# A change to a kernel

A Trainium2 kernel in raw Bass. Each change is traced through the code before it is run; then its result is given, and at the end why.

## The inputs

From the reference program:

~~~python
D_MODEL = 1024
BATCH = 1
SEQ = 256
DEPTH = 2
N_MIXERS = 4
RMS_EPS = 1e-6
D_FF = ((8 * D_MODEL // 3 + 255) // 256) * 256
DA_HEAD_DIM = 64
DA_HEADS = D_MODEL // (2 * DA_HEAD_DIM)
DA_QBLOCK = 128
RT_HEADS = 4
RT_KEY_DIM = D_MODEL // RT_HEADS
RT_VAL_DIM = 2 * RT_KEY_DIM
RT_CHUNK = 128
SG_WIDTH = 3 * D_MODEL
SG_GROUPS = 8
SG_CHUNK = 128
LRU_WIDTH = ((4 * D_MODEL // 3 + 255) // 256) * 256
LRU_BLOCK = 128
LRU_BLOCKS = LRU_WIDTH // LRU_BLOCK
CONV_WIDTH = 4
RG_C = 8.0
DEPTH_2 = 1
CHUNK = 64
N_PAST_CHUNKS = 8
BAND = (N_PAST_CHUNKS + 1) * CHUNK
ATT_HEADS = 8
ATT_HEAD_DIM = 64
ATT_WIDTH = ATT_HEADS * ATT_HEAD_DIM
MAX_REL = 256
N_REL = 2 * MAX_REL + 1
DN_HEADS = 4
DN_HEAD_DIM = 128
DN_WIDTH = DN_HEADS * DN_HEAD_DIM
CONV_K = 4
D_FF_2 = 4 * D_MODEL
EPS = 1e-6
SPLITS = [ATT_WIDTH, 2 * ATT_WIDTH, 3 * ATT_WIDTH,
          3 * ATT_WIDTH + 3 * DN_WIDTH,
          3 * ATT_WIDTH + 4 * DN_WIDTH,
          3 * ATT_WIDTH + 4 * DN_WIDTH + DN_HEADS]
def setup_inputs(seed=0):
    out = dict(first_inputs(seed))
    for name, value in second_inputs(seed + 1).items():
        if name != "x":
            out[name + "_2"] = value
    return out
def setup_inputs(seed=0):
    import zlib
    import numpy as np
    out = dict(_drawn_inputs(seed))
    spreads = {}
    factors = {'ffn1_norm': 2.981,
     'ffn2_norm': 4.856,
     'da_q_gain': 2.907,
     'da_k_gain': 2.851,
     'da_subln': 3.195,
     'rt_subln': 32.218,
     'att_q_gain_2': 3.797,
     'att_k_gain_2': 3.771,
     'att_out_gain_2': 21.867,
     'dn_out_gain_2': 32.512,
     'rel_bias_2': 7.787,
     'dn_a_log_2': 5.125,
     'ffn_norm_gain_2': 8.0}
    for name, (base, spread) in spreads.items():
        noise = np.random.default_rng([zlib.crc32(name.encode()), seed]).standard_normal(out[name].shape)
        drawn = base * np.exp(spread * noise) if base else spread * noise
        out[name] = __import__('jax').numpy.asarray(drawn.astype(out[name].dtype))
    for name, factor in factors.items():
        out[name] = (out[name] * factor).astype(out[name].dtype)
    return out
~~~

## The kernel

This version passes the check below. Parts that the changes do not touch are left out, as marked.

~~~python
from contextlib import ExitStack
import numpy as np
import concourse.bass as bass
from concourse import mybir
ALU = mybir.AluOpType
ACT = mybir.ActivationFunctionType
AX_X = mybir.AxisListType.X
F32 = mybir.dt.float32
F32R = mybir.dt.float32r
P = 128
T = 256
D = 1024
KD = D // P
EPS = 1e-6
RING = 3
# ... lines 16 to 23 left out
DN_H, DN_D, CONV_K = 4, 128, 4
# ... lines 25 to 28 left out
C_IDENT = 0
# ... lines 30 to 59 left out
def first_then_second_block(nc, A, out):
    ctx = ExitStack()
    with ctx:
        def sb(name, shape, dt=F32):
            return ctx.enter_context(nc.sbuf_tensor(name, shape, dt))
        def sem(name):
            return ctx.enter_context(nc.semaphore(name))
# ... lines 67 to 74 left out
        with nc.sbuf_tensor("relu", [P, 2, 512], F32) as relu:
# ... lines 76 to 84 left out
        with nc.sbuf_tensor("room_r", [P, 2 * 6144], F32R) as room_r:
            pass
        room = sb("room", [P, 2 * 6144])
        rstd_row = room[:, 2 * 6144 - T:2 * 6144]
# ... lines 89 to 94 left out
        rstd = sb("rstd", [P, 2])
# ... lines 96 to 116 left out
        da_proj, at = carve(0, 2, 3072)
        prob, at = carve(at, 2, 2, 384)
        prob1, at = carve(at, 384)
        mixed, at = carve(at, 2, 384)
        mixT, at = carve(at, 384)
        head_out, at = carve(at, 2, P)
        da_lam, at = carve(at, 4, DA_DH)
        lam_prod, at = carve(at, 2, DA_DH)
        subln, at = carve(at, P)
        rt_g, at = carve(2 * 4 * D, 2, RT_H * RT_DV)
# ... lines 127 to 143 left out
        mx_row, at = carve(2 * 3 * 512 - T, T)
        mx_gate, at = carve(at, 2, 512)
        mx_att, at = carve(at, 3, 2, 512)
        free = at
        conv_in, at = carve(at, 12, CONV_K - 1 + T)
        conv_v, at = carve(at, 4, T)
# ... lines 150 to 173 left out
        dn_val = room[:, free:free + 512]
        dn_kcT = room[:, free + 2560:free + 3072].rearrange("p (h n) -> p h n", h=4)
        dn_state = xg[:, 0, 0:512]
        dn_vnew = [square[:, 0:512], room[:, free + 2048:free + 2560]]
# ... lines 178 to 201 left out
        bank = [ctx.enter_context(nc.psum_tensor(f"bank{i}", [P, 512], F32)) for i in range(8)]
        ident = table[:, C_IDENT:C_IDENT + P]
# ... lines 204 to 214 left out
        gain_ready = sem("gain_ready")
# ... lines 216 to 221 left out
        rstd_ready = sem("rstd_ready")
        pool_chain = sem("pool_chain")
# ... lines 224 to 230 stand in the diff
        gate_ready = sem("gate_ready")
        act_ready = sem("act_ready")
# ... lines 233 to 352 left out
        first = {}
        total = 0
        PHASES = [("ffn0", FFN_BLOCKS), ("da_in", 12), ("da_out", 4), ("ffn1", FFN_BLOCKS),
                  ("ffn2", FFN_BLOCKS), ("rt_in", 24), ("rt_out", 8), ("ffn3", FFN_BLOCKS),
# ... lines 357 to 363 left out
        NORM_OF = {"ffn0": 0, "da_in": 1, "ffn1": 2, "ffn2": 3, "rt_in": 4, "ffn3": 5, "mix_in": 6, "ff2": 7}
        SCALES = {0: 1, 2: 2, 3: 3, 5: 5, 7: 6}
        RT_TURNED = 3 * FFC
        MX_TURNED = 4 * FFC + 4
        WHOLE = [0, FFC, 2 * FFC, 3 * FFC + 4, MX_TURNED + 3]
        def piece(tensor, q):
            return tensor[:, q % 2, (q // 2) * 512:(q // 2) * 512 + 512]
        def gain_of(g, k):
# ... lines 372 to 377 stand in the diff
                    if a not in ("da_in", "rt_in", "mix_in")]
        level = [table[:, C_LEVEL + n * CHUNK:C_LEVEL + n * CHUNK + CHUNK].unsqueeze(1).to_broadcast([P, 8, CHUNK])
                 for n in range(LEVELS)]
        cum = table[:, C_CUM:C_CUM + P]
        last_row = table[:, C_LAST:C_LAST + P]
        sum_mask = table[:, C_OWN_CUM:C_OWN_CUM + CHUNK].unsqueeze(1).to_broadcast([P, 8, CHUNK])
        own_idents = table[:, C_OWN_IDENT:C_OWN_IDENT + CHUNK].unsqueeze(1).to_broadcast([P, 8, CHUNK])
        def quarter(ap, b):
            return ap[:, 4 * b:4 * b + 4, :]
        def wide(ap):
# ... lines 388 to 393 stand in the diff
            def claim(n, turns):
                sp.wait_ge(lo_ready, n + 1 + RING * turns)
            def load_in_pair(n, w, j, c, turns=0):
                claim(n, turns)
                rows = w.rearrange("(j k p) n -> j p k n", k=4, p=P)[j]
                dst = raw[:, n % RING, :].rearrange("p (k h n) -> p k h n", k=4, h=2)
                for h in range(2):
                    sp.dma_start(dst[:, :, h, :], rows[:, :, bass.ds(c * 256 + h * FF, 256)])\
                        .then_inc(raw_full[n % RING], 16)
            def load_in(n, w, j, col, turns=0):
                claim(n, turns)
                rows = w.rearrange("(j k p) n -> j p k n", k=4, p=P)[j]
                dst = raw[:, n % RING, :].rearrange("p (k n) -> p k n", k=4)
                for h in range(2):
                    sp.dma_start(dst[:, 2 * h:2 * h + 2, :], rows[:, 2 * h:2 * h + 2, bass.ds(col, 512)])\
# ... lines 409 to 414 left out
            def load_first_half(kh):
                rows = ffn_weights[0][0].rearrange("(j k p) n -> j p k n", k=4, p=P)[0]
                dst = raw[:, 0, :].rearrange("p (k h n) -> p k h n", k=4, h=2)
                ks = slice(2 * kh, 2 * kh + 2)
                for h in range(2):
                    sp.dma_start(dst[:, ks, h, :], rows[:, ks, h * FF:h * FF + 256])\
# ... lines 421 to 454 left out
            def load_da():
# ... lines 456 to 459 left out
                sp.dma_start(da_lam[:, :, :], A["da_lambda"][0].partition_broadcast(P)).then_inc(da_small, 16)
                sp.dma_start(subln[:, :], A["da_subln"][0].partition_broadcast(P)).then_inc(da_small, 16)
                sp.dma_start(bias[:, :, :].rearrange("p h n -> p (h n)"), A["c_alibi"]).then_inc(bias_full, 16)
            def load_mix():
                w = A["w_in_2"][0].rearrange("(k p) n -> p k n", p=P)
                sp.dma_start(tail_w[:, :, :], w[:, :, 3584:3592]).then_inc(mx_small, 16)
                for dst, src in ((a_log, A["dn_a_log_2"][0]), (dt_bias, A["dn_dt_bias_2"][0])):
                    sp.dma_start(dst[:, :], src.partition_broadcast(P)).then_inc(mx_small, 16)
# ... lines 468 to 482 left out
            ffn(1, first["ffn1"])
            ffn(2, first["ffn2"])
# ... lines 485 to 487 left out
            ffn(3, first["ffn3"])
# ... lines 489 to 494 left out
        def _(act):
            def split(n, turns=0):
# ... lines 497 to 503 stand in the diff
                    if 2 * g + t:
                        act.wait_ge(ss_ready, 2 * g + t)
                    act.activation(square[:, :], x[:, t, :], ACT.Square, accum_out=sumsq[:, t:t + 1])\
                        .then_inc(ss_ready, 1)
                def split_half(n, kh):
                    act.wait_ge(raw_full[n] if n or kh else raw_half, 32)
                    at = slice(kh * 1024, kh * 1024 + 1024)
                    act.activation(w_hi[:, n, at], raw[:, n, at], ACT.Copy).then_inc(hi_ready if kh else hi_half, 1)
                def hi(half):
                    for k in range(4 * half, 4 * half + 4):
                        act.wait_ge(xt_psum, 4 * g + 2 * half + k % 2 + 1)
                        if k % 4 >= 2:
                            act.wait_ge(xt_lo_ready, 8 * g + k - 1)
                        act.activation(xT_hi[:, k, :], turned_x(k), ACT.Copy, scale=gain_of(g, k)).then_inc(xt_hi_ready, 1)
                if g == 0:
                    act.wait_ge(gain_ready, 1)
                    hi(0)
                    split_half(0, 0)
                    hi(1)
                    split_half(0, 1)
                    split_half(1, 0)
                    split_half(1, 1)
                    for q in range(4):
                        act.wait_ge(x_full[q], 16)
                    squares(0)
                    squares(1)
                    return
                act.wait_ge(gain_ready, 2)
                hi(0)
# ... lines 533 to 538 stand in the diff
                act.activation(dst, bank[at + b][:, T:2 * T], ACT.Copy).then_inc(cross_ready, 1)
            def ffn(f, n0):
                cb = FFC * f
                def silu(c, i=0, at=4):
                    for b in range(4):
                        if b == 2 and (c or f):
                            act.wait_ge(ht_lo_ready, cb + c + i)
                        if b == 3:
                            act.wait_ge(gate_ready, cb + c + 1 + i)
                            act.activation(relu[:, 0, :], relu[:, 1, :], ACT.Silu).then_inc(act_ready, 1)
                            used(act, n0 + (1 if c == 0 else 3), i)
                            act.activation(hid[:, 0, T:2 * T], bank[at + 3][:, T:2 * T], ACT.Copy)\
                                .then_inc(cross_ready, 1)
                        else:
                            dst = (relu, relu, hid)[b][:, 0, b % 2 * T:b % 2 * T + T]
                            cross_terms(b, at, 3 * (WHOLE[f] + c) + b + 1 + 3 * i, dst)
                def turn(c, i=0, at=0):
                    act.wait_ge(hid_ready, 2 * (cb + c + 1) + 2 * i)
# ... lines 557 to 569 stand in the diff
                    split(n0 + 4, turns=i)
                    split(n0 + 5, turns=i)
                    silu(1, i)
# ... lines 573 to 581 left out
            def ff2(n0):
                def take(c, n_j1, i=0, turns=0, at=4):
                    for b in range(4):
                        dst = relu[:, b // 2, b % 2 * T:b % 2 * T + T]
                        if c and b == 0:
                            act.wait_ge(ht_lo_ready, 44 + 2 * c + 2 * i)
                        if b < 3:
                            cross_terms(b, at, 3 * (WHOLE[4] + c) + b + 1 + 3 * i, dst)
                        else:
                            used(act, n_j1, turns)
                            act.activation(dst, bank[at + 3][:, T:2 * T], ACT.Copy).then_inc(cross_ready, 1)
                def turn(c, n, b, i=0, turns=0):
                    act.wait_ge(hid_ready, 88 + 4 * c + 2 * b + 2 + 4 * i)
                    used(act, n + b, turns)
                    act.activation(flat(hT_hi[:, 2 * b:2 * b + 2, :]), relu[:, b, :], ACT.Copy).then_inc(ht_hi_ready, 1)
# ... lines 597 to 612 left out
            def read_chunk(n0, m0, m, dst, func=ACT.Copy, pair=None):
                for t in range(2):
                    if t == 0:
                        act.wait_ge(proj_done, m0 + m + 1)
                        if m0 + m == 0:
                            act.wait_ge(rstd_ready, NORM_OF["da_in"] + 1)
                    else:
                        used(act, n0 + 2 * m + 1)
                    src = bank[(m % 3 if pair is None else pair) * 2 + t]
                    act.activation(dst[:, t, :], src[:, :], func, scale=rstd[:, t:t + 1])\
                        .then_inc(proj_read, 1)
            def da():
# ... lines 625 to 647 left out
                def turned_mix(h):
# ... lines 649 to 651 left out
                    act.activation(mixT[:, :], bank[4][:, 0:384], ACT.Copy).then_inc(da_mixT, 1)
# ... lines 653 to 661 left out
                def turned_out(h):
                    act.wait_ge(da_oT_psum, h + 1)
                    act.activation(da_oT[h][0], bank[4][:, 0:T], ACT.Copy).then_inc(da_oT_hi, 1)
# ... lines 665 to 716 left out
            def rt():
                n0, n1 = first["rt_in"], first["rt_out"]
                def turned_y(h):
                    dst, _, at = rt_yT[h]
                    for t in range(2):
                        act.wait_ge(yT_psum, 2 * h + t + 1)
                        act.activation(dst[:, at:at + 4, t * P:t * P + P], by_four(bank[(6 if h else 0) + t][:, :]),
                                       ACT.Copy).then_inc(yT_hi, 1)
# ... lines 725 to 730 left out
                for m in range(12):
                    if m:
                        split(n0 + 2 * m + 2)
                    if m >= 8:
                        act.wait_ge(rt_decayed, 2 * (m - 8) + 2)
                        act.activation(rt_att_hi[:, m % 2, :], rt_att[:, m % 2, :], ACT.Copy).then_inc(rt_att_hi_ready, 1)
# ... lines 737 to 750 left out
                    if m == 4:
                        act.wait_ge(rstd_ready, NORM_OF["rt_in"] + 1)
                    read_chunk(n0, 2, m, rt_chunk[m - 4], ACT.Silu if m >= 8 else ACT.Copy, rt_pair[m])
# ... lines 754 to 768 left out
            def mix():
                n0, n1 = first["mix_in"], first["mix_out"]
                def tap(s):
                    act.wait_ge(mx_conv_in, s + 1)
                    for k in range(4):
                        c = 4 * s + k
                        act.activation(conv_out[s][:, k, :], conv_in[:, c, 0:T], ACT.Copy, scale=conv_w[:, c:c + 1])\
# ... lines 776 to 779 left out
                def tokens(s):
                    for t in range(2):
                        act.wait_ge(mx_tok_psum, 2 * s + t + 1)
                        act.activation(flat(quarter(dn_tok[s], t)), bank[6 + t][:, :], ACT.Copy)\
# ... lines 784 to 796 left out
                def turned_probabilities(h):
# ... lines 798 to 800 left out
                    act.activation(probT, bank[2][:, 0:384], ACT.Copy).then_inc(mx_PT, 1)
                def turned_output(p, b):
                    for t in range(2):
                        act.wait_ge(yT_psum, 8 + 2 * p + t + 1)
                        act.activation(xT_hi[:, 4 * p:4 * p + 4, t * P:t * P + P], by_four(bank[b + t][:, :]), ACT.Copy)\
                            .then_inc(yT_hi, 1)
# ... lines 807 to 813 stand in the diff
                    .then_inc(mx_small, 16)
                act.dma_start(dn_gain, A["dn_out_gain_2"][0].partition_broadcast(P)).then_inc(mx_small, 16)
                act.dma_start(out_gain, A["att_out_gain_2"][0].partition_broadcast(P)).then_inc(mx_small, 16)
                dst = [mx_att[:, m, :, :] for m in range(3)] + [mx_gate]
                def read(m):
                    read_chunk(n0, 11, m, dst[m - 3], ACT.Silu if m == 6 else ACT.Copy, mx_pair[m])
                def cross(m):
                    for b in range(4):
# ... lines 822 to 824 left out
                            cross_terms(b, m % 2 * 4, 3 * (MX_TURNED + m) + b + 1, cross_room[b])
                        else:
                            used(act, n0 + 2 * m + 1)
# ... lines 828 to 835 stand in the diff
                split(n0 + 4)
                act.wait_ge(mx_convw_psum, 1)
                act.activation(conv_w[:, :], bank[0][:, 0:48], ACT.Copy).then_inc(mx_convw, 1)
# ... lines 839 to 848 left out
                act.activation(tail_row, bank[6][0:8, 0:T], ACT.Copy).then_inc(mx_tail_sb, 1)
                split(n0 + 8)
                tap(2)
                act.wait_ge(rstd_ready, NORM_OF["mix_in"] + 1)
                act.wait_ge(mx_tail, 2)
                for t in range(2):
                    act.activation(tail_ab[:, t, :], bank[6][:, t * 8:t * 8 + 8], ACT.Copy, scale=rstd[:, t:t + 1])\
# ... lines 856 to 892 left out
                for c in range(2):
                    act.wait_ge(mx_aT_psum, 2 * c + 1)
                    act.activation(flat(qT[:, 2 * c:2 * c + 2, :]), bank[2 - 2 * c][:, :], ACT.Copy, scale=att_gain[:, 0:1])\
                        .then_inc(mx_aq, 1)
                for s in range(2):
                    for t in range(2):
                        act.wait_ge(mx_back_psum, 2 * s + t + 1)
                        act.activation((dn_qhT, dn_khT)[s][:, :, t * P:t * P + P], by_four(bank[4 + s * 2 + t][:, :]),
                                       ACT.Copy).then_inc(mx_back, 1)
# ... lines 902 to 904 left out
                for n in range(1, LEVELS):
                    act.wait_ge(mx_Y, n)
                    act.activation(flat(dn_Y), bank[4][:, :], ACT.Copy).then_inc(mx_Ysb, 1)
# ... lines 908 to 915 left out
                act.activation(dn_XT_whole[first_half, :, second_half], by_pair(bank[5][first_half, :]), ACT.Copy,
# ... lines 917 to 919 left out
                for t in range(2):
                    act.activation(relu[:, 0, :], att_y[:, t, :], ACT.Square, accum_out=head_ss[:, t:t + 1])\
# ... lines 922 to 924 left out
                act.activation(dn_val, bank[5][:, :], ACT.Copy).then_inc(mx_valsb, 1)
# ... lines 926 to 937 left out
            act.dma_start(ident, A["c_table"][:, C_IDENT:C_IDENT + P]).then_inc(table_full, 16)
# ... lines 939 to 942 left out
            act.wait_ge(pool_chain, 1)
            act.activation(lam[:, :], neghalf[:, 0:1], ACT.Silu)
            norm(0)
# ... lines 946 to 957 stand in the diff
            ff2(first["ff2"])
            for q in range(4):
                act.wait_ge(resid_done, 4 * (len(last_out) - 1) + q + 1)
# ... lines 961 to 963 left out
        def _(pool):
# ... lines 965 to 969 left out
            def norm(g):
                pool.wait_ge(ss_ready, 2 * (g + 1))
                link(pool.tensor_scalar(meansq[:, :], sumsq[:, :], 1.0 / D, EPS, ALU.mult, ALU.add))
                pool.tensor_tensor(rstd[:, :], meansq[:, :], neghalf[:, 0:2], ALU.pow).then_inc(rstd_ready, 1)
                if g in (0, 2, 3, 5):
                    pool.wait_ge(rstd_ready, g + 1)
                    pool.tensor_scalar(out_scale[:, :], rstd[:, :], 0.5, None, ALU.mult).then_inc(scale_ready, 1)
                elif g == 4:
                    pool.wait_ge(rstd_ready, g + 1)
                    pool.tensor_scalar(out_scale[:, :], rstd[:, :], RT_DK ** -0.5, None, ALU.mult).then_inc(scale_ready, 1)
                    link(pool.tensor_scalar(head_eps[:, :], meansq[:, :], EPS, None, ALU.mult))
                elif g == 7:
                    pool.wait_ge(rstd_ready, g + 1)
                    pool.tensor_tensor(out_scale[:, :], rstd[:, :], rstd[:, :], ALU.mult).then_inc(scale_ready, 1)
            def da():
# ... lines 985 to 989 left out
                pool.tensor_copy(ident_r, ident)
# ... lines 991 to 1039 left out
            def mix():
# ... lines 1041 to 1044 left out
                pool.wait_ge(rstd_ready, 7)
# ... lines 1046 to 1104 left out
        def _(dve):
# ... lines 1106 to 1149 left out
            def biased_maximum(dst, scores, bias, low):
                return dve.tensor_tensor_reduce(dst, scores, bias, -1.0, 3.0e38, ALU.add, ALU.min, low)
            def residual(phase, q, scale):
# ... lines 1153 to 1156 left out
                if scale is None and q == 0:
                    dve.wait_ge(scale_ready, SCALES[phase])
                factor = out_scale[:, q % 2:q % 2 + 1] if scale is None else scale
# ... lines 1160 to 1162 left out
            def norm(g, scale=None, n=None):
                def lo(half):
                    for k in range(4 * half, 4 * half + 4):
                        dve.wait_ge(xt_hi_ready, 8 * g + k + 1)
                        dve.scalar_tensor_tensor(xT_lo[:, k, :], turned_x(k), gain_of(g, k), xT_hi[:, k, :].bitcast(F32),
                                                 ALU.mult, ALU.subtract).then_inc(xt_lo_ready, 1)
                def split_half(n, kh):
                    dve.wait_ge(hi_ready if kh else hi_half, n + 1)
                    at = slice(kh * 1024, kh * 1024 + 1024)
                    dve.tensor_tensor(w_lo[:, n, at], raw[:, n, at], w_hi[:, n, at].bitcast(F32), ALU.subtract)\
                        .then_inc(lo_ready if kh else lo_half, 1)
                if g == 0:
                    def take_gains(part):
                        dve.wait_ge(gain_psum, part + 1)
                        cols = slice(32 * part, 32 * part + 32)
                        dve.tensor_copy(gain_cols[:, cols], bank[3 + part][:, cols]).then_inc(gain_ready, 1)
                    take_gains(0)
                    dve.wait_ge(gain_ready, 1)
                    lo(0)
                    split_half(0, 0)
                    lo(1)
                    split_half(0, 1)
                    split_half(1, 0)
                    split_half(1, 1)
                    take_gains(1)
                    return
                residual(g - 1, 0, scale)
                residual(g - 1, 1, scale)
                residual(g - 1, 2, scale)
                lo(0)
                residual(g - 1, 3, scale)
                split(n)
                lo(1)
            def whole(dst, at, b, cross, count):
                dve.wait_ge(cross_ready, count)
                dve.tensor_tensor(dst, bank[at + b][:, 0:T], cross, ALU.add).then_inc(in_taken, 1)
            def ffn(f, n0):
                cb = FFC * f
                def hidden(c, i=0, at=4):
                    done = 4 * (WHOLE[f] + c) + 4 * i
                    cols = [slice(0, T), slice(T, 2 * T)]
# ... lines 1204 to 1213 stand in the diff
                        if b == 0:
                            dve.wait_ge(act_ready, cb + c + 1 + i)
                        dve.wait_ge(in_taken, done + b + 3)
                        dve.tensor_tensor(hid[:, 0, cols[b]], hid[:, 1, cols[b]], relu[:, 0, cols[b]], ALU.mult)\
# ... lines 1218 to 1238 left out
            def da():
# ... lines 1240 to 1246 left out
                def normalise(half, s):
                    for t in range(2):
# ... lines 1249 to 1252 left out
                        dve.tensor_tensor(qk, qk, qk_rstd[:, u, :].unsqueeze(2).to_broadcast([P, 8, DA_DH]),
# ... lines 1254 to 1357 left out
            def rt():
# ... lines 1359 to 1374 left out
                for m in range(12):
# ... lines 1376 to 1395 left out
                    elif m < 8:
                        if m == 4:
                            dve.wait_ge(in_taken, 4 * (RT_TURNED + 4))
                        for t in range(2):
                            dve.wait_ge(proj_read, 6 + 2 * (2 + m) + t + 1)
                            dve.scalar_tensor_tensor(rt_v_lo[m - 4][:, t, :], bank[2 * rt_pair[m] + t][:, :], rstd[:, t:t + 1],
# ... lines 1402 to 1412 left out
            def mix():
                n0, n1 = first["mix_in"], first["mix_out"]
                by_t = lambda ap: ap.rearrange("p (t h) -> p t h", t=2)
                each_t = lambda ap: ap.unsqueeze(1).to_broadcast([P, 2, DN_H])
# ... lines 1417 to 1429 left out
                        .then_inc(mx_g, 1)
                def take_conv(m):
                    for b in range(4):
# ... lines 1433 to 1441 stand in the diff
                        dve.wait_ge(mx_conv_in, s + 1)
                    for j in taps:
                        for k in range(4):
# ... lines 1445 to 1449 left out
                            dst = conv_out[s][:, k, :]
                            dve.scalar_tensor_tensor(dst, conv_in[:, c, j:j + T], conv_w[:, 12 * j + c:12 * j + c + 1],
                                                     dst, ALU.mult, ALU.add).then_inc(mx_conv, 1)
# ... lines 1453 to 1456 left out
                def att_normalise(s):
                    dve.wait_ge(qk_rnorm, 8 + s + 1)
                    for t in range(2):
                        u = 2 * s + t
                        qk = mx_att[:, s, t, :].rearrange("p (g d) -> p g d", d=AT_DH)
                        dve.tensor_tensor(qk, qk, att_rs[:, 8 * u:8 * u + 8].unsqueeze(2).to_broadcast([P, 8, AT_DH]),
# ... lines 1463 to 1478 left out
                def att_out(g):
# ... lines 1480 to 1482 left out
                    for t in range(2):
                        dve.tensor_tensor(att_y[:, t, g * 256:g * 256 + 256].rearrange("p (g d) -> p g d", d=AT_DH),
                                          bank[3][:, :].rearrange("p (h t d) -> p t h d", h=4, t=2)[:, t],
                                          att_recip[:, t, 4 * g:4 * g + 4].unsqueeze(2).to_broadcast([P, 4, AT_DH]),
                                          ALU.mult).then_inc(mx_ao, 1)
                norm(6, None, n0 + 1)
                dve.memset(conv_in[:, :, 0:3], 0.0).then_inc(mx_zero, 1)
# ... lines 1490 to 1574 left out
                for n in range(1, LEVELS):
# ... lines 1576 to 1581 left out
                    if n + 1 < LEVELS:
                        for z, (dst, src) in enumerate(((dn_X, bank[5]), (dn_XT, bank[6]))):
# ... lines 1584 to 1586 left out
                            dve.tensor_tensor(flat(dst), flat(dst), src[:, :], ALU.subtract).then_inc(mx_inv, 1)
# ... lines 1588 to 1658 left out
            ffn(3, first["ffn3"])
# ... lines 1660 to 1665 left out
        def _(pe):
            def split_product(dst, lT_hi, lT_lo, r_hi, r_lo, start, stop):
                pe.matmul(dst, lT_hi, r_hi, start=start, stop=False)
                pe.matmul(dst, lT_hi, r_lo, start=False, stop=False)
                return pe.matmul(dst, lT_lo, r_hi, start=False, stop=stop)
            def wait_block(n, turns):
                pe.wait_ge(lo_ready, n + 1 + RING + RING * turns)
            def turn(g, half):
# ... lines 1674 to 1678 left out
                for odd in range(2):
                    for k in (4 * half + odd, 4 * half + odd + 2):
                        for t in range(2):
                            tr = pe.transpose(turned_x(k)[:, t * P:t * P + P], x[:, t, k * P:k * P + P], ident)
                    tr.then_inc(xt_psum, 1)
            def in_block(n, j, banks, turns=0, norm=None, done=None):
                wait_block(n, turns)
                hi, lo = by_four(w_hi[:, n % RING, :]), by_four(w_lo[:, n % RING, :])
                for t in range(2):
                    if norm is not None and j == 0 and t == 1:
                        turn(norm, 1)
                    tok = slice(t * P, t * P + P)
                    for k in range(4):
                        if norm is not None and t == 0:
# ... lines 1693 to 1698 left out
            def out_block(n, lhs, k0, start, stop, turns=0, norm=None, accs=range(4)):
# ... lines 1700 to 1702 left out
                for q in accs:
                    if q == 3 and norm is not None:
# ... lines 1705 to 1708 left out
                        mm = split_product(bank[q][:, :], lhs[0][:, k0 + k, tok], lhs[1][:, k0 + k, tok],
                                           hi[:, k, cols], lo[:, k, cols], start and k == 0, stop and k == 1)
                    if stop and q < 3:
# ... lines 1712 to 1718 stand in the diff
                def uppers(b):
                    for k in range(4):
                        if turning and b == 0:
# ... lines 1722 to 1729 left out
                def lowers(b):
                    for k in range(4):
                        if norm is not None and j == 1 and b == 0:
# ... lines 1733 to 1752 left out
                elif j == 0:
                    for b in range(4):
                        if free is not None:
                            pe.wait_ge(in_taken, free + b + 1)
# ... lines 1757 to 1759 left out
                else:
                    for b in range(4):
                        lowers(b)
                    for b in range(4):
# ... lines 1764 to 1776 stand in the diff
                rows = slice(32 * part, 32 * part + 32)
                pe.transpose(bank[3 + part][:, rows], gain_rows[rows, :], ident[rows, rows]).then_inc(gain_psum, 1)
            def first_block():
                hi, lo = by_four(w_hi[:, 0, :]), by_four(w_lo[:, 0, :])
                pe.wait_ge(gain_ready, 1)
# ... lines 1782 to 1797 left out
            def ffn(f, n0):
                g = NORM_OF[f"ffn{f}"]
                cb = FFC * f
                if f == 0:
# ... lines 1802 to 1811 stand in the diff
                    out_block(n0 + 4, (hT_hi, hT_lo), 0, start, False, turns=i)
                chunk(1, 0, True)
                with pe.Fori(1, FFC - 1) as i:
# ... lines 1815 to 1817 left out
            def ff2(n0):
# ... lines 1819 to 1822 left out
                def chunk(c, n, start=False, i=0, turns=0):
                    whole_block(n, 0, 4, turns, free=None if start else 4 * (WHOLE[4] + c - 1) + 4 * i)
                    whole_block(n + 1, 1, 4, turns)
                    out(c - 1, n + 2, start, False, i, turns)
                whole_block(n0, 0, 0, norm=7)
                whole_block(n0 + 1, 1, 0, norm=7)
# ... lines 1829 to 1835 left out
            def da():
                n0 = first["da_in"]
                both = ident_r.unsqueeze(1).to_broadcast([P, 2, P])
                def out_part(h, q):
# ... lines 1840 to 1843 left out
                    elif h == 0 and q == 2:
# ... lines 1845 to 1852 left out
                    elif h == DA_H - 1:
                        mm.then_inc(acc_done, 1)
                def half_block(u, t):
                    n, m, j = n0 + u, u // 2, u % 2
                    if t == 0:
# ... lines 1858 to 1861 left out
                        elif j == 0:
# ... lines 1863 to 1872 left out
                def turn_qk(c):
                    for s in range(2):
                        for h in range(2):
                            for t in range(2):
                                at = s * D + (2 * c + h) * P
                                tr = pe.transpose(bank[(6, 0, 0, 2)[c] + s][:, h * T + t * P:h * T + t * P + P],
                                                  da_proj[:, t, at:at + P], ident)
                        tr.then_inc(qk_turned, 1)
                def scores(i):
# ... lines 1882 to 1892 left out
                    for m in range(2):
                        pe.matmul(S[m][:, 0:384].rearrange("p (c n) -> p c n", c=3)[:, 0::2, :], diag_bias[:, i, :],
                                  both, start=False, stop=False)
                        pe.matmul(S[m][:, P:T], off_bias[:, i, :], ident_r, start=False, stop=True)\
                            .then_inc(scores_ready, 1)
                def turn_mix(h):
# ... lines 1899 to 1905 left out
                    for b in range(3):
                        tr = pe.transpose(bank[4][:, b * P:b * P + P], mixed[:, h % 2, b * P:b * P + P], ident)
                    tr.then_inc(da_mixT_psum, 1)
# ... lines 1909 to 1917 left out
                def turn_out(h):
# ... lines 1919 to 1922 left out
                    for t in range(2):
                        tr = pe.transpose(bank[4][:, t * P:t * P + P], head_out[:, t, 0:P], ident)
                    tr.then_inc(da_oT_psum, 1)
# ... lines 1926 to 1979 left out
            def rt():
                n0, n1 = first["rt_in"], first["rt_out"]
                def turn_y(h):
# ... lines 1983 to 1985 left out
                    for t in range(2):
                        for k in range(4):
                            at = h * 512 + k * P
                            tr = pe.transpose(bank[(6 if h else 0) + t][:, k * P:k * P + P], rt_g[:, t, at:at + P], ident)
                        tr.then_inc(yT_psum, 1)
                for m in range(4):
                    for j in range(2):
                        whole_block(n0 + 2 * m + j, j, m % 2 * 4, norm=4 if m == 0 else None,
                                    free=4 * (RT_TURNED + m - 2) if m >= 2 else None)
# ... lines 1995 to 2035 left out
            def mix():
# ... lines 2037 to 2060 left out
                def to_tokens(s):
                    pe.wait_ge(mx_silu, s + 1)
                    for t in range(2):
                        for h in range(4):
                            tr = pe.transpose(bank[6 + t][:, h * P:h * P + P],
                                              conv_out[s][:, h, t * P:t * P + P], ident)
                        tr.then_inc(mx_tok_psum, 1)
                def turn_att(c):
                    for s in range(2):
                        for k in range(2):
                            for t in range(2):
                                at = (2 * c + k) * P
                                tr = pe.transpose(bank[2 - 2 * c + s][:, k * T + t * P:k * T + t * P + P],
                                                  mx_att[:, s, t, at:at + P], ident)
                        tr.then_inc(mx_aT_psum, 1)
# ... lines 2076 to 2084 left out
                def values(h):
# ... lines 2086 to 2088 left out
                    for b in range(3):
                        tr = pe.transpose(bank[2][:, b * P:b * P + P], prob_a[h % 3][:, b * P:b * P + P], ident)
                    tr.then_inc(mx_PT_psum, 1)
# ... lines 2092 to 2106 left out
                def by_head(dst, lhsT, rhs, start=True, stop=True):
                    for h in range(4):
                        at = slice(h * P, h * P + P)
                        mm = pe.matmul(dst[:, at], lhsT[:, h, :], rhs[:, at], start=start and (stop or h == 0),
                                       stop=stop and (start or h == 3))
                    return mm
                def turn_output(p, src, b):
                    for t in range(2):
                        for k in range(4):
# ... lines 2116 to 2124 stand in the diff
                    if m == 1:
# ... lines 2126 to 2132 stand in the diff
                            pe.wait_ge(in_taken, 4 * (MX_TURNED + 2))
                            tail()
                        elif m == 3:
                            pe.wait_ge(mx_tail_sb, 1)
                            for t in range(2):
                                tr = pe.transpose(bank[6][:, t * 8:t * 8 + 8], tail_row[:, t * P:t * P + P], ident[0:8, 0:8])
                            tr.then_inc(mx_tail, 1)
                        elif m == 4 and j == 0:
                            pe.wait_ge(in_taken, 4 * (MX_TURNED + 3))
                        elif m == 4:
# ... lines 2143 to 2145 left out
                        elif m == 5 and j == 0:
# ... lines 2147 to 2150 left out
                        elif m == 5:
                            pe.wait_ge(mx_last_diff, 1)
                            to_tokens(0)
                        elif m == 6 and j == 0:
# ... lines 2155 to 2160 left out
                        elif m == 6:
# ... lines 2162 to 2172 left out
                for s in range(2):
                    pe.wait_ge(mx_dnn, s + 1)
                    for t in range(2):
                        for h in range(4):
                            tr = pe.transpose(bank[4 + s * 2 + t][:, h * P:h * P + P], dn_tok[s][:, 4 * t + h, :], ident)
                        tr.then_inc(mx_back_psum, 1)
# ... lines 2179 to 2310 left out
~~~

## The check

Each version is built for the chip and then run in the instruction-level simulator with its race detector on. The run must end, and the outputs must be finite and agree with the reference within bounds. A version can fail by a data race, a semaphore race, a deadlock, NaN or inf, wrong values, a read of memory that it has not written, or a refusal by the build. The simulator fills memory that was never written with NaN and refuses most reads of bytes that still belong to an earlier tile.

## Change 1, to the kernel above

~~~diff
--- before.py
+++ after.py
@@ -224,7 +224,7 @@
         dve_chain = sem("dve_chain")
         in_done = sem("in_done")
         scale_ready = sem("scale_ready")
-        row_psum = sem("row_psum")
+        row_sent = sem("row_sent")
         row_ready = sem("row_ready")
         cross_ready = sem("cross_ready")
         in_taken = sem("in_taken")
@@ -372,6 +372,8 @@
             return gain_cols[:, GAIN_ROW[g] + k:GAIN_ROW[g] + k + 1]
         def turned_x(k):
             return bank[4 + k // 4 * 2 + k % 2][:, k % 4 // 2 * T:k % 4 // 2 * T + T]
+        def by_token(row, k):
+            return row.rearrange("p (n t) -> p t n", t=2).unsqueeze(1).to_broadcast([P, k, 2, P])
         def by_four(ap):
             return ap.rearrange("p (k n) -> p k n", k=4)
         last_out = [first[a] + b - 1 for a, b in PHASES
@@ -388,6 +390,7 @@
             return ap.unsqueeze(2).to_broadcast([P, ap.shape[1], P])
         def used(eng, n, turns=0):
             eng.wait_ge(wt_used, RING + n + 1 + RING * turns)
+        rstd_rows = nc.dram_tensor("rstd_rows", (5, T), F32, kind="Internal").ap()
         block = ctx.enter_context(nc.Block())
         @block.sync
         def _(sp):
@@ -497,7 +500,13 @@
                 act.wait_ge(raw_full[n % RING], 32 * (n // RING + 1) + 32 * turns)
                 used(act, n - RING, turns)
                 act.activation(w_hi[:, n % RING, :], raw[:, n % RING, :], ACT.Copy).then_inc(hi_ready, 1)
-            def norm(g, n=None):
+            def send_row(r, g):
+                act.wait_ge(rstd_ready, g + 1)
+                act.dma_start(rstd_rows[r].rearrange("(p t) -> p t", t=2), rstd[:, :]).then_inc(row_sent, 16)
+            def fetch_row(r, dst):
+                act.wait_ge(row_sent, 16 * (r + 1))
+                act.dma_start(dst, rstd_rows[r].partition_broadcast(P)).then_inc(row_ready, 16)
+            def norm(g, n=None, row=None):
                 def squares(t):
                     if g:
                         act.wait_ge(resid_done, 4 * (g - 1) + t + 3)
@@ -533,6 +542,8 @@
                 squares(0)
                 squares(1)
                 hi(1)
+                if row is not None:
+                    send_row(row, g)
                 split(n + 2)
             def cross_terms(b, at, ready, dst):
                 act.wait_ge(in_done, ready)
@@ -557,13 +568,11 @@
                     if at == 0:
                         used(act, n0 + 1, i)
                     act.activation(flat(hT_hi[:, at:at + 2, :]), hid[:, 0, :], ACT.Copy).then_inc(ht_hi_ready, 1)
-                def row():
-                    act.wait_ge(row_psum, f + 1)
-                    act.activation(rstd_row, bank[4][:, 0:T], ACT.Copy).then_inc(row_ready, 1)
                 if f == 0:
                     split(n0 + 2)
+                    send_row(0, 0)
                 split(n0 + 3)
-                row()
+                fetch_row(f, rstd_row)
                 silu(0, at=0)
                 with act.Fori(0, FFC - 2) as i:
                     turn(0, i)
@@ -807,7 +816,7 @@
                 act.wait_ge(rt_decayed, 2 * RT_H)
                 act.dma_start(bias[:, :, :], bass.AP(A["rel_bias_2"].tensor, MAX_REL - (P - 1), [[1, P], [N_REL, AT_H], [1, T]]))\
                     .then_inc(mx_bias, 16)
-                norm(6, n0)
+                norm(6, n0, row=4)
                 act.wait_ge(gain_psum, 2)
                 act.wait_ge(resid_done, 24)
                 act.dma_start(conv_row, A["dn_conv_w_2"][0].rearrange("j (c p) -> (j c) p", p=P))\
@@ -828,8 +837,7 @@
                             act.activation(cross_room[3], bank[m % 2 * 4 + 3][:, T:2 * T], ACT.Copy)\
                                 .then_inc(cross_ready, 1)
                 split(n0 + 3)
-                act.wait_ge(row_psum, 5)
-                act.activation(mx_row, bank[4][:, 0:T], ACT.Copy).then_inc(row_ready, 1)
+                fetch_row(4, mx_row)
                 cross(0)
                 act.wait_ge(mx_small, MX_SMALL)
                 act.activation(tail_hi[:, :, :], tail_w[:, :, :], ACT.Copy).then_inc(mx_tail_hi, 1)
@@ -946,12 +954,12 @@
             act.dma_start(table[:, P:], A["c_table"][:, P:]).then_inc(table_full, 16)
             ffn(0, first["ffn0"])
             da()
-            norm(2, first["ffn1"])
+            norm(2, first["ffn1"], row=1)
             ffn(1, first["ffn1"])
-            norm(3, first["ffn2"])
+            norm(3, first["ffn2"], row=2)
             ffn(2, first["ffn2"])
             rt()
-            norm(5, first["ffn3"])
+            norm(5, first["ffn3"], row=3)
             ffn(3, first["ffn3"])
             mix()
             norm(7, first["ff2"])
@@ -1204,10 +1212,10 @@
                     for b in range(2):
                         whole(relu[:, 1, cols[b]], at, b, relu[:, 0, cols[b]], done + b + 1)
                     if at == 0:
-                        dve.wait_ge(row_ready, f + 1)
+                        dve.wait_ge(row_ready, 16 * (f + 1))
                     dve.wait_ge(in_taken, done + 2)
-                    both = relu[:, 1, :].rearrange("p (k n) -> p k n", k=2)
-                    dve.tensor_tensor(both, both, rstd_row.unsqueeze(1).to_broadcast([P, 2, T]), ALU.mult)\
+                    both = relu[:, 1, :].rearrange("p (k t n) -> p k t n", k=2, t=2)
+                    dve.tensor_tensor(both, both, by_token(rstd_row, 2), ALU.mult)\
                         .then_inc(gate_ready, 1)
                     for b in range(2):
                         whole(hid[:, 1, cols[b]], at, 2 + b, hid[:, 0, cols[b]], done + b + 3)
@@ -1433,9 +1441,9 @@
                         whole(conv_in[:, 4 * m + b, 3:3 + T], m % 2 * 4, b, cross_room[b], 4 * (MX_TURNED + m) + b + 1)
                     dve.wait_ge(in_taken, 4 * (MX_TURNED + m) + 4)
                     if m == 0:
-                        dve.wait_ge(row_ready, 5)
-                    taken = conv_in[:, 4 * m:4 * m + 4, 3:3 + T]
-                    dve.tensor_tensor(taken, taken, mx_row.unsqueeze(1).to_broadcast([P, 4, T]), ALU.mult)\
+                        dve.wait_ge(row_ready, 16 * 5)
+                    taken = conv_in[:, 4 * m:4 * m + 4, 3:3 + T].rearrange("p k (t n) -> p k t n", t=2)
+                    dve.tensor_tensor(taken, taken, by_token(mx_row, 4), ALU.mult)\
                         .then_inc(mx_conv_in, 1)
                 def convolve(s, taps=range(1, CONV_K)):
                     if 1 in taps:
@@ -1712,7 +1720,7 @@
                         mm.then_inc(acc_done, 1)
                     elif q == 3:
                         mm.then_inc(wt_used, 1)
-            def whole_block(n, j, at, turns=0, norm=None, free=None, row=None):
+            def whole_block(n, j, at, turns=0, norm=None, free=None):
                 wait_block(n, turns)
                 hi, lo = by_four(w_hi[:, n % RING, :]), by_four(w_lo[:, n % RING, :])
                 turning = norm is not None and j == 0
@@ -1764,13 +1772,6 @@
                         mm = uppers(b)
                         if b < 3:
                             mm.then_inc(in_done, 1)
-                        if row is not None and b == 0:
-                            pe.wait_ge(gain_ready, 2)
-                            pe.wait_ge(rstd_ready, norm + 1)
-                            for t in range(2):
-                                tr = pe.matmul(bank[4][:, t * P:t * P + P], rstd[:, t:t + 1].to_broadcast([P, P]), ident,
-                                               start=t == 0, stop=t == 1)
-                            tr.then_inc(row_psum, 1)
                 mm.then_inc(wt_used, 1)
             def turn_gains(part):
                 pe.wait_ge(gain_full[part], (32, 48)[part])
@@ -1802,10 +1803,10 @@
                     first_block()
                 else:
                     whole_block(n0, 0, 0, norm=g)
-                whole_block(n0 + 1, 1, 0, norm=g, row=True)
+                whole_block(n0 + 1, 1, 0, norm=g)
                 def chunk(c, i, start):
-                    if start:
-                        pe.wait_ge(row_ready, f + 1)
+                    if start and f == 0:
+                        pe.wait_ge(gain_ready, 2)
                     whole_block(n0 + 2, 0, 4, turns=i, free=None if start else 4 * WHOLE[f] + 4 * i)
                     whole_block(n0 + 3, 1, 4, turns=i)
                     pe.wait_ge(ht_lo_ready, cb + c + i)
@@ -2116,9 +2117,7 @@
                             tr = pe.transpose(bank[b + t][:, k * P:k * P + P], src[:, t, k * P:k * P + P], ident)
                         tr.then_inc(yT_psum, 1)
                 for m in range(3):
-                    if m == 1:
-                        pe.wait_ge(row_ready, 5)
-                    elif m == 2:
+                    if m == 2:
                         pe.wait_ge(mx_convw, 1)
                     whole_block(n0 + 2 * m, 0, m % 2 * 4, norm=6 if m == 0 else None,
                                 free=4 * MX_TURNED if m == 2 else None)
@@ -2126,7 +2125,7 @@
                         pe.wait_ge(mx_small, MX_SMALL)
                         pe.wait_ge(in_taken, 4 * MX_TURNED + 1)
                         pe.transpose(bank[0][:, 0:48], conv_row, ident[0:48, 0:48]).then_inc(mx_convw_psum, 1)
-                    whole_block(n0 + 2 * m + 1, 1, m % 2 * 4, norm=6 if m == 0 else None, row=True if m == 0 else None)
+                    whole_block(n0 + 2 * m + 1, 1, m % 2 * 4, norm=6 if m == 0 else None)
                 for m in range(3, 7):
                     for j in range(2):
                         if m == 3 and j == 0:
~~~

### Trace

1. Hunks in order.
   - Semaphore `row_psum` becomes `row_sent`.
   - New view `by_token(row, k)`, shape [128, k, 2, 128].
   - New DRAM tensor `rstd_rows`, 5 x 256 F32.
   - ACT gains `send_row` (rstd to DRAM), `fetch_row` (DRAM to an SBUF row) and a `row` argument to `norm`.
   - `norm` calls `send_row` between `hi(1)` and `split(n + 2)`.
   - ACT's ffn drops the bank 4 copy, sends row 0 when f is 0, and fetches row f into `rstd_row`.
   - ACT's mix passes `row=4` and fetches into `mx_row`.
   - The calls `norm(2)`, `norm(3)`, `norm(5)` get rows 1, 2, 3.
   - DVE waits `row_ready` at multiples of 16 and multiplies by `by_token`, in `hidden` and `take_conv`.
   - PE loses the broadcast matmul into bank 4 with its waits on `gain_ready` and `rstd_ready`; it loses `wait_ge(row_ready, f + 1)` (replaced by `gain_ready` 2 for f = 0) and `wait_ge(row_ready, 5)` in mix.

2. Layout. `rstd[:, t]` holds token t*128 + p: PE transposes `x[:, t, ...]` into columns `t * P:t * P + P`. The send view `"(p t) -> p t"` puts element (p, t) at DRAM index 2p + t. After the broadcast, every partition holds that order. `by_token` takes `"p (n t) -> p t n"`, so (t, n) reads index 2n + t, the rstd of token t*128 + n. Check: token 129 is t=1, n=1, index 3, written from rstd[1, 1]. The destination view `"p (k t n)"` with k=2, t=2 gives n=128, columns k*256 + t*128 + n, which matches. In `take_conv`, the columns `3:3 + T` split as t=2, n=128 with k=4. Values agree.

3. Operand legality. Each operand has three free dims: (k, 2, 128) with row steps (0, 1, 2); `conv_in` has row pitch 259 and steps (259, 128, 1). The Trainium skill's page on DVE operands describes the `s3s3d3_tt` layout as three 3-D patterns, which three free dims fit. All are F32 SBUF starting at partition 0. Shapes are equal: [128, 2, 2, 128] and [128, 4, 2, 128]. The DMAs move F32 to F32, no cast, issued from ACT. A 256-element 1-D `partition_broadcast(P)` has the form used for `out_gain`, and the target is 128 x 256. The send writes 8 bytes per partition; small, but legal.

4. Is rstd written before each send? `send_row(r, g)` waits `rstd_ready` g + 1, and pool's `norm(g)` raises it once: values 1, 3, 4, 6, 7 for g = 0, 2, 3, 5, 6. The later `wait_ge(rstd_ready, 7)` in pool's mix agrees with one increment per norm.

5. Can pool overwrite rstd while the send still reads it? Pool's next norm waits `ss_ready, 2 * (g + 1)`. Those increments come from ACT's next squares, and ACT has by then passed `fetch_row`, which waits `row_sent` 16*(r+1). That full count means the DMA has finished. The hazard closes.

6. Semaphore counts. Trips: send 0, wait 16, fetch 0, DVE waits 16; send 1, wait 32, fetch 1, DVE waits 32; last: send 4, wait 80, fetch 4, DVE waits `16 * 5`. Can two DMAs share the count in flight? The next send follows the previous wait on ACT. The next fetch follows DVE's use of the earlier row: ACT's silu waits `gate_ready`, raised by the multiply that waited `row_ready`. So neither semaphore mixes two DMAs. The DRAM read follows the write through the full `row_sent`, as the DMA page demands of a dependent DMA. Each row has its own DRAM slot.

7. Destination reuse. `rstd_row` is columns 12032 to 12288 of `room`. `rt_g` starts at 8192 with 2*4*512 = 4096 columns, so it ends at 12288 and overlaps. Could fetch 3 overwrite it while PE still turns it? ACT's `norm(5)` waits `resid_done` for phase 4, which follows the output product and so `turn_y`. ACT issues the fetch after that. The printed da buffers end at 9984; any later ones fall under the same residual order. An earlier DVE multiply on `rstd_row` is ordered through `gate_ready`. `mx_row` is columns 2816 to 3072; its earlier tenant `da_proj` in da is closed likewise. Hidden tenants at ffn0 and in mix cannot be judged, though the instruction sits where the old copy sat, only without the PE wait.

8. What did the removed PE waits protect? The old `row_ready` wait kept chunk 1's `whole_block(n0 + 2, 0, 4, ...)` from overwriting bank 4 while ACT copied the row. No row is in bank 4 now. Other bank 4 to 7 readers are the `turned_x` reads. DVE's `lo` for each k reads the bank after ACT's `xt_hi_ready`, and raises `xt_lo_ready`. The j = 1 block uses `xT_lo` for k = 4..7, under `if norm is not None and j == 1 and b == 0:`; the body is left out, but the products need those values. DVE's increments run in k order, so k = 0..3 are covered.

9. Bank 4 also takes the second gain turn, `bank[3 + part]` with part 1, read by `take_gains(1)`. The removed block's `gain_ready` 2 ordered that read against the row matmul. The new `if start and f == 0: pe.wait_ge(gain_ready, 2)` stands before the first chunk write to bank 4, and the j = 1 block before it writes banks 0 to 3. For f > 0 PE has already passed that wait. The hazard closes.

10. Mix at m = 1 writes banks 4 to 7 with `free=None`. The last users are `turned_x` of norm 6, consumed before the m = 0, j = 1 products. m = 2 still waits `mx_convw` and `free=4 * MX_TURNED`. `in_done` and `wt_used` keep their counts, since the row matmul raised only `row_psum`.

11. Deadlock. ACT now blocks on `rstd_ready` before `split(n + 2)`. Pool's `norm(g)` needs only `ss_ready`, which ACT raised in `squares(1)` before `hi(1)`. Its own waits are self-produced. For g = 0, the squares end `norm(0)`, before the send. In mix, ACT later issues the `mx_small` loads; if pool waited on those before its `norm(6)`, a cycle would form, but lines 1041 to 1044 are left out and no printed line shows that. DVE's residuals and `lo` come before `split(n + 2)` is needed. No printed cycle.

12. Leftovers. The printed uses of `row_psum` are all removed, `row=` goes from both `whole_block` calls, and rt and ff2 never passed it.

13. Weighing. The riskiest new access is the asynchronous row write and read; it closes on `act.wait_ge(row_sent, 16 * (r + 1))` and `dve.wait_ge(row_ready, 16 * (f + 1))`. Bank 4 closes on the retained `gain_ready` wait. Residual doubt lies in hidden room tenants and pool's order in mix. The forecast is a pass.

Verdict before the run: it passes the check (chance of passing: 82 in 100).

### Result

The version passed the check. It also gave the right result on a Trainium2 chip.

## Why change 1 passed

A near version was refused by the build:

~~~text
ValueError: Your last dimension for rstd_rows ap.ap=[[1, 128], [128, 2]] isn't contiguous! This results in O(n) DMAs for 1 element each. Fix or silence with `dma_start(..., allow_slow_non_contiguous=True)` or `with nc.allow_non_contiguous_dma(reason=...)`, which add [1, 1] padding
  line 495, in first_then_second_block: @block.scalar
  line 953, in _: ffn(0, first["ffn0"])
  line 571, in ffn: send_row(0, 0)
  line 503, in send_row: act.dma_start(rstd_rows[r].rearrange("(t p) -> p t", p=P), rstd[:, :]).then_inc(row_sent, 16)
~~~

From that version to this one:

~~~diff
--- before.py
+++ after.py
@@ -373,4 +373,6 @@
         def turned_x(k):
             return bank[4 + k // 4 * 2 + k % 2][:, k % 4 // 2 * T:k % 4 // 2 * T + T]
+        def by_token(row, k):
+            return row.rearrange("p (n t) -> p t n", t=2).unsqueeze(1).to_broadcast([P, k, 2, P])
         def by_four(ap):
             return ap.rearrange("p (k n) -> p k n", k=4)
@@ -501,5 +503,5 @@
             def send_row(r, g):
                 act.wait_ge(rstd_ready, g + 1)
-                act.dma_start(rstd_rows[r].rearrange("(t p) -> p t", p=P), rstd[:, :]).then_inc(row_sent, 16)
+                act.dma_start(rstd_rows[r].rearrange("(p t) -> p t", t=2), rstd[:, :]).then_inc(row_sent, 16)
             def fetch_row(r, dst):
                 act.wait_ge(row_sent, 16 * (r + 1))
@@ -1213,6 +1215,6 @@
                         dve.wait_ge(row_ready, 16 * (f + 1))
                     dve.wait_ge(in_taken, done + 2)
-                    both = relu[:, 1, :].rearrange("p (k n) -> p k n", k=2)
-                    dve.tensor_tensor(both, both, rstd_row.unsqueeze(1).to_broadcast([P, 2, T]), ALU.mult)\
+                    both = relu[:, 1, :].rearrange("p (k t n) -> p k t n", k=2, t=2)
+                    dve.tensor_tensor(both, both, by_token(rstd_row, 2), ALU.mult)\
                         .then_inc(gate_ready, 1)
                     for b in range(2):
@@ -1441,6 +1443,6 @@
                     if m == 0:
                         dve.wait_ge(row_ready, 16 * 5)
-                    taken = conv_in[:, 4 * m:4 * m + 4, 3:3 + T]
-                    dve.tensor_tensor(taken, taken, mx_row.unsqueeze(1).to_broadcast([P, 4, T]), ALU.mult)\
+                    taken = conv_in[:, 4 * m:4 * m + 4, 3:3 + T].rearrange("p k (t n) -> p k t n", t=2)
+                    dve.tensor_tensor(taken, taken, by_token(mx_row, 4), ALU.mult)\
                         .then_inc(mx_conv_in, 1)
                 def convolve(s, taps=range(1, CONV_K)):
~~~

The version holds because the DRAM side of the send keeps a contiguous last dimension. `rstd_rows[r].rearrange("(p t) -> p t", t=2)` has steps [2, 128] and [1, 2], so each partition sends one run of two F32 values, 8 bytes. The near version wrote `"(t p) -> p t"`, whose pattern is the message's [[1, 128], [128, 2]]: the last step is 128 elements, and the build refused it at `send_row(0, 0)`. The message gives the rule; the Trainium skill's DMA page adds that a non-contiguous last dimension lowers to one descriptor per element.

That order interleaves the tokens: rstd of token t*128 + p lies at index 2p + t. `by_token`, with `"p (n t) -> p t n"`, reads 2n + t for (t, n), and the destination views split their 256 columns as t=2, n=128, so every column meets its own factor. With the old multiply views the interleaved row would have scaled most tokens by another token's rstd; that mixture is not run.

The asynchronous path is ordered by full counts: `act.wait_ge(row_sent, 16 * (r + 1))` before the read of DRAM, and `dve.wait_ge(row_ready, 16 * (f + 1))` or `16 * 5` before the multiplies. Bank 4 keeps its gain read safe through `pe.wait_ge(gain_ready, 2)`.

The trace in hindsight. The forecast was right. Step 2, which matched index 2p + t on both sides, decided the values, and steps 5 and 6 the ordering. Step 3 passed the send as "small, but legal" without naming the contiguous last step of 1 that the build tests, the one place where the near version fell. Step 7 left hidden `room` tenants open, step 8 relied on a wait whose body is left out, and step 11 left pool's mix lines 1041 to 1044 open; the pass settles these for the simulator, and the chip run gave the right result.

To carry over. When a small per-partition tile is sent to DRAM to be reread as a row, check that the last dimension of the DRAM pattern has step 1, and that every reader of the row undoes the order this imposes.
